# A change to a kernel

A Trainium2 kernel in Tile. Each change is traced through the code before it is run; then its result is given, and at the end why.

## The inputs

From the reference program:

~~~python
D_MODEL = 1024
BATCH = 1
SEQ = 512
DEPTH = 2
N_MIXERS = 2
N_S5_LAYERS = (DEPTH + 1) // 2
N_ATTN_LAYERS = DEPTH // 2
S5_GROUP = 16
S5_GROUPS = D_MODEL // S5_GROUP
S5_STATE = 64
S5_DT_MIN = 1e-3
S5_DT_MAX = 1e-1
S5_EIG_CLIP = -1e-4
ATTN_HEAD_DIM = 64
ATTN_HEADS = D_MODEL // (2 * ATTN_HEAD_DIM)
Q_BLOCK = 128
REL_BUCKETS = 32
REL_MAX_DIST = 128
D_FF = 2816
CONV_WIDTH = 3
NORM_EPS = 1e-6
SUBLN_EPS = 1e-5
kernel_name = "hybrid_s5_diffattn_convffn_encoder"
_drawn_inputs = setup_inputs
def setup_inputs(seed: int = 0) -> dict:
    key = jax.random.key(seed)
    ks = jax.random.split(key, 32)
    nA, nB = N_S5_LAYERS, N_ATTN_LAYERS
    G, P, C = S5_GROUPS, S5_STATE, S5_GROUP
    D, F, dh = D_MODEL, D_FF, ATTN_HEAD_DIM
    nrm = jax.random.normal
    f32 = jnp.float32
    lam_im_base = jnp.pi * jnp.arange(P, dtype=f32)
    return {
        "x": nrm(ks[0], (BATCH, SEQ, D), f32),
        "rel_bias": 0.5 * nrm(ks[1], (REL_BUCKETS, ATTN_HEADS), f32),
        "norm_mix_g": 1.0 + 0.02 * nrm(ks[2], (DEPTH, D), f32),
        "norm_ffn_g": 1.0 + 0.02 * nrm(ks[3], (DEPTH, D), f32),
        "final_norm_g": 1.0 + 0.02 * nrm(ks[4], (D,), f32),
        "s5_lambda_re": -0.5 + 0.01 * nrm(ks[5], (nA, 2, G, P), f32),
        "s5_lambda_im": lam_im_base + 0.01 * nrm(ks[6], (nA, 2, G, P), f32),
        "s5_log_step": jax.random.uniform(ks[7], (nA, 2, G), f32,
                                          minval=math.log(S5_DT_MIN), maxval=math.log(S5_DT_MAX)),
        "s5_b_re": nrm(ks[8], (nA, 2, G, P, C), f32) * (0.5 / C) ** 0.5,
        "s5_b_im": nrm(ks[9], (nA, 2, G, P, C), f32) * (0.5 / C) ** 0.5,
        "s5_c_re": nrm(ks[10], (nA, 2, G, C, P), f32) * (0.5 / P) ** 0.5,
        "s5_c_im": nrm(ks[11], (nA, 2, G, C, P), f32) * (0.5 / P) ** 0.5,
        "s5_d": nrm(ks[12], (nA, D), f32),
        "s5_glu_w": nrm(ks[13], (nA, D, D), f32) * D ** -0.5,
        "s5_glu_b": 0.01 * nrm(ks[14], (nA, D), f32),
        "attn_w_qkv": nrm(ks[15], (nB, D, 3 * D), f32) * D ** -0.5,
        "attn_lambda_q1": 0.1 * nrm(ks[16], (nB, dh), f32),
        "attn_lambda_k1": 0.1 * nrm(ks[17], (nB, dh), f32),
        "attn_lambda_q2": 0.1 * nrm(ks[18], (nB, dh), f32),
        "attn_lambda_k2": 0.1 * nrm(ks[19], (nB, dh), f32),
        "attn_subln_g": 1.0 + 0.02 * nrm(ks[20], (nB, 2 * dh), f32),
        "attn_w_o": nrm(ks[21], (nB, D, D), f32) * D ** -0.5,
        "ffn_w_up": nrm(ks[22], (DEPTH, D, 2 * F), f32) * D ** -0.5,
        "ffn_conv_w": nrm(ks[23], (DEPTH, CONV_WIDTH, 2 * F), f32) * CONV_WIDTH ** -0.5,
        "ffn_conv_b": 0.01 * nrm(ks[24], (DEPTH, 2 * F), f32),
        "ffn_w_down": nrm(ks[25], (DEPTH, F, D), f32) * F ** -0.5,
    }
def setup_inputs(seed=0):
    import zlib
    import numpy as np
    out = dict(_drawn_inputs(seed))
    spreads = {}
    factors = {'norm_ffn_g': 2.976,
     'final_norm_g': 24.284,
     's5_lambda_re': 200.0,
     's5_glu_b': 8.0,
     'attn_subln_g': 84.306,
     'ffn_conv_b': 4.931,
     's5_lambda_im': 24.32,
     's5_log_step': 25.515,
     's5_b_re': 33.728,
     's5_b_im': 33.56,
     's5_c_re': 33.704,
     's5_c_im': 33.4}
    for name, (base, spread) in spreads.items():
        noise = np.random.default_rng([zlib.crc32(name.encode()), seed]).standard_normal(out[name].shape)
        drawn = base * np.exp(spread * noise) if base else spread * noise
        out[name] = __import__('jax').numpy.asarray(drawn.astype(out[name].dtype))
    for name, factor in factors.items():
        out[name] = (out[name] * factor).astype(out[name].dtype)
    return out
~~~

## The kernel

This version passes the check below. Parts that the changes do not touch are left out, as marked.

~~~python
import math
from contextlib import ExitStack
import numpy as np
import concourse.bass as bass
import concourse.tile as tile
from concourse import mybir
from concourse._compat import with_exitstack
F32 = mybir.dt.float32
F32R = mybir.dt.float32r
I32 = mybir.dt.int32
AF = mybir.ActivationFunctionType
ALU = mybir.AluOpType
AX = mybir.AxisListType
PSUM = bass.MemoryType.PSUM
D = 1024
T = 512
NF = 22
LAMBDA_INIT = 0.8 - 0.6 * math.exp(-0.3 * 1)
EXP_C = [1.0 / math.factorial(k) for k in range(8)]
LOG2E = 1.4426950408889634
LN2_HI = 0.693359375
LN2_LO = -2.12194440e-4
MAGIC = 12582912.0
# ... lines 24 to 26 left out
PI_CLAMP = 3.1415925
C_GLUB, C_MIX1, C_FFN0, C_FFN1, C_FIN, C_CW, C_CB, C_SUB = 0, 8, 16, 24, 32, 40, 304, 392
NVEC = 393
@with_exitstack
def trunk(ctx, tc, xs, xt, sp, bx, cx, sv, vec, lamv, biasw, wglu, wup, wdn, wv, wqk, wo, out):
    nc = tc.nc
    V, S, G, PE, SY = nc.vector, nc.scalar, nc.gpsimd, nc.tensor, nc.sync
    def pool(name, bufs, side=None, space=None):
        kw = dict(name=name, bufs=bufs, reuse_waits="tile")
        if side:
            kw["side"] = side
        if space:
            kw["space"] = space
        return tc.alloc_tile_pool(**kw)
# ... lines 41 to 44 left out
    def arena(dt, shape, name):
        return ap_.tile(shape, dt, tag="A", name=name)
    u = hup.tile([128, 64, 64], F32, tag="hu", name="u")
    s5c = pool("s5c", 1, "left")
    spt = s5c.tile([128, 3, 64], F32, name="spt")
    sct = s5c.tile([128, 192], F32, name="sct")
    svt = s5c.tile([128, 64 + 16 + 16 + 128], F32, name="svt")
    ident = const.tile([128, 128], F32, name="ident")
    vect = const.tile([128, NVEC], F32, name="vect")
    izp = pool("iz", 1, "left")
    IZ = izp.tile([128, 64, 2, 2, 32], F32, name="IZ")
    syp = pool("syp", 4, "left")
    cpool = pool("cpool", 1, "right")
    cxt = cpool.tile([128, 2, 2048 + 16], F32, name="cxt")
    PR = cpool.tile([128, 8, 128], F32, name="PR")
    PI = cpool.tile([128, 8, 128], F32, name="PI")
# ... lines 61 to 76 left out
    ones = const.tile([128, 1], F32, name="ones")
    V.memset(ones, 1.0)
    warm = s5c.tile([128, 1], F32, name="warm")
    S.activation(warm, ones, AF.Sin)
    units = [(wglu[i], 2048) for i in range(4)]
    def ffn_units(l):
        us = [(wup[l, j], 2048) for j in range(12)]
        us += [(wdn[l, m], 1408) for m in range(8)]
        us += [(wup[l, j], 2048) for j in range(12, 22)]
        us += [(wdn[l, 8 + m], 1408) for m in range(8)]
        return us
# ... lines 88 to 92 left out
    class WStream:
        def __init__(self):
            self.raw, self.hl, self.nd, self.ns, self.cur = {}, {}, 0, 0, -1
        def dma(self):
            i = self.nd
            if i < len(units):
                src, n = units[i]
                r = self.rawp.tile([128, 2048], F32, tag="raw", name=f"raw{i}")
                SY.dma_start(out=r[:, 0:n], in_=src)
                self.raw[i] = r
                self.nd += 1
        def split(self, half, parts="hl", eng=V):
            i = self.ns
            if i >= len(units):
                return
            n = units[i][1]
            if half == 0 and "h" in parts:
                self.hl[i] = (
                    self.whl.tile([128, 2048], F32R, tag="hi", name=f"hi{i}"),
                    self.whl.tile([128, 2048], F32R, tag="lo", name=f"lo{i}"),
                )
            h0, h1 = (0, n // 256 * 128) if half == 0 else (n // 256 * 128, n)
            hi, lo = self.hl[i]
            if "h" in parts:
                S.activation(hi[:, h0:h1], self.raw[i][:, h0:h1], AF.Copy)
            if "l" in parts:
                eng.tensor_tensor(lo[:, h0:h1], self.raw[i][:, h0:h1], hi[:, h0:h1].bitcast(F32), op=ALU.subtract)
                if half == 1:
                    del self.raw[i]
                    self.ns += 1
        def start(self):
            self.cur += 1
            while self.nd < min(self.cur + 3, len(units)):
                self.dma()
            return self.hl.pop(self.cur)
    ws = WStream()
    def rsqrt(dst, src, tmp, iters=3, V=V):
        V.tensor_scalar(dst.bitcast(I32), src.bitcast(I32), -0.5, 1597463007.0, op0=ALU.mult, op1=ALU.add)
        for _ in range(iters):
            V.tensor_tensor(tmp, dst, dst, op=ALU.mult)
            if V is G:
                V.tensor_tensor(tmp, tmp, src, op=ALU.mult)
                V.tensor_scalar(tmp, tmp, -0.5, 1.5, op0=ALU.mult, op1=ALU.add)
                V.tensor_tensor(dst, dst, tmp, op=ALU.mult)
                continue
            V.scalar_tensor_tensor(tmp, tmp, -0.5, src, op0=ALU.mult, op1=ALU.mult)
            V.scalar_tensor_tensor(dst, tmp, 1.5, dst, op0=ALU.add, op1=ALU.mult)
    def chains(*gens):
        live = list(gens)
        while live:
            for g in list(live):
                try:
                    next(g)
                except StopIteration:
                    live.remove(g)
    psc = pool("psc", 1, space=PSUM)
    ps1 = pool("ps1", 1, space=PSUM)
    uf = u.rearrange("p g j -> p (g j)")
    nxt = [0]
    def tmp(n=64):
        o = nxt[0]
        nxt[0] += n
        assert nxt[0] <= 4096
        return tsc[:, o:o + n]
    ssp = ps1.tile([128, 512], F32, tag="k", name="ssp", bufs=2)
    def squares(i0, i1):
        for i in range(i0, i1):
            S.activation(sq[:, 1024 * i:1024 * i + 1024], uf[:, 1024 * i:1024 * i + 1024], AF.Square)
        for i in range(2 * i0, 2 * i1):
            PE.matmul(ssp, lhsT=bd, rhs=sq[:, 512 * i:512 * i + 512], start=(i == 0), stop=(i == 7))
    squares(0, 2)
    def gain(g0, g1):
        for gi in range(g0, g1):
            S.activation(u[:, gi], u[:, gi], AF.Copy, scale=gnu[:, gi:gi + 1])
    def ugain(c):
        ug = u[:, 8 * c:8 * c + 8]
        G.tensor_tensor(ug, ug, gnu[:, 8 * c:8 * c + 8].unsqueeze(2).to_broadcast([128, 8, 64]), op=ALU.mult)
    NGA = 40
    lre, lim, lst = spt[:, 0], spt[:, 1], spt[:, 2]
    def vexp(dst, z):
        n, r, p = tmp(), tmp(), tmp()
        V.tensor_scalar(z, z, -87.0, 88.0, op0=ALU.max, op1=ALU.min)
        yield
        V.tensor_scalar(n, z, LOG2E, MAGIC, op0=ALU.mult, op1=ALU.add)
        yield
        V.tensor_scalar(n, n, MAGIC, None, op0=ALU.subtract)
# ... lines 179 to 183 left out
        V.tensor_scalar(p, r, EXP_C[7], None, op0=ALU.mult)
# ... lines 185 to 188 left out
        V.tensor_scalar(r.bitcast(I32), n, 127.0, 8388608.0, op0=ALU.add, op1=ALU.mult)
        yield
        V.scalar_tensor_tensor(dst, p, 1.0, r, op0=ALU.add, op1=ALU.mult)
        yield
    step, mag, ang, nn, rr, sh, cs, sn, zz = (tmp() for _ in range(9))
    nr, den, q1, q2, q3, q4 = (tmp() for _ in range(6))
    def ch_den():
        V.tensor_scalar(lre, lre, -1e-4, None, op0=ALU.min)
        yield
        V.tensor_tensor(q1, lre, lre, op=ALU.mult)
        yield
        V.tensor_tensor(q2, lim, lim, op=ALU.mult)
        yield
        V.tensor_tensor(den, q1, q2, op=ALU.add)
        yield
        V.reciprocal(den, den)
        yield
    def ch_ang():
        V.tensor_tensor(ang, step, lim, op=ALU.mult)
# ... lines 208 to 210 left out
        V.tensor_scalar(nn, nn, MAGIC, None, op0=ALU.subtract)
# ... lines 212 to 219 left out
        S.activation(sh, rr, AF.Sin, scale=0.5)
# ... lines 221 to 225 left out
        V.tensor_tensor(cs, sh, sh, op=ALU.mult)
# ... lines 227 to 229 left out
    def ch_mag():
        V.tensor_tensor(zz, step, lre, op=ALU.mult)
        yield
        yield from vexp(mag, zz)
# ... lines 234 to 237 left out
    PRh = s5c.tile([128, 9, 64], F32, name="PRh")
    PIh = s5c.tile([128, 9, 64], F32, name="PIh")
# ... lines 240 to 245 left out
    def cmul(orr, oi, ar, ai, br, bi, n, alt=0, V=V):
        v = [m[:, 0:64 * n] for m in (gbuf if V is G else mbuf[4 * alt:4 * alt + 4])]
        if n > 1:
            v = [m.rearrange("p (k d) -> p k d", d=64) for m in v]
        V.tensor_tensor(v[0], ar, br, op=ALU.mult)
        yield
        V.tensor_tensor(v[1], ai, bi, op=ALU.mult)
        yield
        V.tensor_tensor(v[2], ar, bi, op=ALU.mult)
        yield
        V.tensor_tensor(v[3], ai, br, op=ALU.mult)
        yield
        V.tensor_tensor(orr, v[0], v[1], op=ALU.subtract)
        yield
        V.tensor_tensor(oi, v[2], v[3], op=ALU.add)
        yield
    def pk(k, n=1):
        if n == 1:
            return PRh[:, k], PIh[:, k]
        return [x[:, k:k + 1].to_broadcast([128, n, 64]) for x in (PRh, PIh)]
    def ch_f():
        V.tensor_scalar(nr, PRh[:, 1], -1.0, None, op0=ALU.add)
# ... lines 268 to 270 left out
        V.tensor_tensor(q1, nr, lre, op=ALU.mult)
# ... lines 272 to 274 left out
        V.tensor_tensor(q2, nr, lim, op=ALU.mult)
        yield
        V.tensor_tensor(q1, q1, q3, op=ALU.add)
        yield
        V.tensor_tensor(q4, q4, q2, op=ALU.subtract)
# ... lines 280 to 285 left out
    def ch_p():
        yield from cmul(*pk(2), *pk(1), *pk(1), 1, alt=1)
        yield from cmul(*pk(4), *pk(2), *pk(2), 1, alt=1)
    rst = s5c.tile([128, 64], F32, name="rst")
# ... lines 290 to 307 left out
    F = {}
    def ftab(g4):
        f = F[g4] = ps1.tile([128, 2, 2, 8, 16], F32, tag="F", name="F", bufs=2)
        for dr in range(2):
            for ti, tab in enumerate((FRh, FIh)):
                src = tab[64 * dr:64 * dr + 64, :, g4 * 16:g4 * 16 + 16]
                if dr == 0:
                    src = src[:, ::-1]
                for ri in range(2):
                    dst = f[64 * ri:64 * ri + 64, dr, ti]
                    sg = 1.0 if ri + ti == 0 else -1.0
                    if g4 + dr == 0:
                        V.tensor_scalar(dst, src, sg, None, op0=ALU.mult)
                    else:
                        S.mul(dst, src, sg)
                    yield
    def unorm(c):
        ub = u[:, 8 * c:8 * c + 8]
        G.tensor_tensor(ub, ub, rst.unsqueeze(1).to_broadcast([128, 8, 64]), op=ALU.mult)
    chains(ftab(0))
    chains(ftab(1))
# ... lines 329 to 338 left out
    KF = syp.tile([128, 64, 16], F32, tag="yy", name="KF")
    KB = syp.tile([128, 64, 16], F32, tag="yy", name="KB")
    Xb, Yb = (bxt[:, i].rearrange("p (d c) -> p d c", c=16) for i in range(2))
    X1, X2 = (cxt[:, i, 0:2048].rearrange("p (d c) -> p d c", c=16) for i in range(2))
    def bc(x, d0):
        return x[:, d0:d0 + 8].unsqueeze(2).to_broadcast([128, 8, 8, 16])
    def kbc(tab):
        return tab.rearrange("p k d -> p d k").unsqueeze(3).to_broadcast([128, 8, 8, 16])
    W = []
    def wbuild():
        for c in range(16):
# ... lines 350 to 352 left out
            d0 = dr * 64 + (2 * b4 + hf) * 8
            dst = W[b4][:, dr, hf * 8:hf * 8 + 8]
            w2 = (cpool if c % 2 or c < C0 else w2p).tile([128, 8, 8, 16], F32, tag="w2", name="w2", bufs=1)
            a1, a2 = PR[:, :, d0:d0 + 8], PI[:, :, d0:d0 + 8]
# ... lines 357 to 359 left out
            yield
            G.tensor_tensor(dst, bc(X1, d0), kbc(a1), op=ALU.mult)
            yield
            if c not in PC:
                G.tensor_tensor(dst, dst, w2, op=ALU.add)
            else:
                for i in range(2):
                    wa = ps2.tile([128, 4, 8, 16], F32, tag="yp", name="wa", bufs=6)
                    part = slice(4 * i, 4 * i + 4)
                    PE.matmul(wa, lhsT=ident, rhs=dst[:, part], start=True, stop=False)
                    PE.matmul(wa, lhsT=ident, rhs=w2[:, part], start=False, stop=True)
                    S.copy(dst[:, part], wa)
            yield
    def tables():
        for dr in range(2):
            for ri in range(2):
                for tab, src in ((PR, PRh), (PI, PIh)):
                    S.mul(tab[64 * ri:64 * ri + 64, :, 64 * dr:64 * dr + 64], src[64 * dr:64 * dr + 64, 1:9],
                          -1.0 if tab is PI and ri == 0 else 1.0)
                    yield
        for e in range(2):
            for dr in range(2):
                rows = slice(64 * dr, 64 * dr + 64)
                av, iv = (x[rows, 8].rearrange("p (r e) -> p r e", e=2)[:, :, e] for x in (PRh, PIh))
                for c0, src, sg in ((32 * dr, av, 1.0), (64 + 64 * dr, iv, 1.0), (96 + 64 * dr, iv, -1.0)):
                    S.mul(sct[64 * e:64 * e + 64, c0:c0 + 32], src, sg)
                    yield
    tgen = tables()
    wgen = wbuild()
    def in_mm(b, vts):
        p2, dr = divmod(b, 2)
        if b < 14:
            ips = psc.tile([128, 4, 2, 64], F32, tag="t", name="ips", bufs=1)
        else:
            ips = ps1.tile([128, 4, 2, 64], F32, tag="F", name="ips", bufs=2)
        for pl in range(4):
            for e in range(2):
                i = 2 * pl + e
                for ri in range(2):
                    PE.matmul(
                        ips[64 * e:64 * e + 64, pl, ri],
                        lhsT=vts[i // 4][:, i % 4, 64 * ri:64 * ri + 64],
                        rhs=u[:, p2 * 8 + i],
                        start=True,
                        stop=True,
                    )
        S.copy(IZ[:, :, dr, :, p2 * 4:p2 * 4 + 4], ips.rearrange("p r i j -> p j i r"))
    def kt(p2, kq):
        ktp = ps1.tile([128, 2, 2, 128], F32, tag="k", name="ktp", bufs=2)
        for dr in range(2):
            for q in range(2):
                PE.transpose(ktp[:, dr, q], kq[:, dr, q], ident)
        for dr, kk in ((0, KF), (1, KB)):
            S.copy(
                kk[:, p2 * 8:p2 * 8 + 8].rearrange("p (q i) c -> p q i c", q=2),
                ktp[:, dr].rearrange("p q (i c) -> p q i c", c=32)[:, :, :, 0:16],
            )
    vtt, kqs = {}, {}
    def vmul(b):
        p2, dr = divmod(b, 2)
        fl = (p2 % 2) * 8
        vb = vs.tile([128, 8, 8, 16], F32, tag="vb", name="vb", bufs=4)
        V.tensor_tensor(vb, bc(Xb, dr * 64 + p2 * 8), kbc(F[p2 // 2][:, dr, 0, :, fl:fl + 8]), op=ALU.mult)
        return vb
    def vmul2(b, vb):
        p2, dr = divmod(b, 2)
        fl = (p2 % 2) * 8
        vb2 = ps1.tile([128, 8, 8, 16], F32, tag="vb2", name="vb2", bufs=1)
        tab = kbc(F[p2 // 2][:, dr, 1, :, fl:fl + 8])
        if b < 15:
            V.tensor_tensor(vb2, bc(Yb, dr * 64 + p2 * 8), tab, op=ALU.mult)
            V_next(b)
            V.tensor_tensor(vb, vb, vb2, op=ALU.add)
        else:
            kfix(6)
            for q in range(2):
                part = slice(4 * q, 4 * q + 4)
                V.tensor_tensor(vb2[:, part], bc(Yb, dr * 64 + p2 * 8)[:, part], tab[:, part], op=ALU.mult)
                V.tensor_tensor(vb[:, part], vb[:, part], vb2[:, part], op=ALU.add)
    def kfix(p2):
        kq, kp = kqs[p2], kpst.pop(p2)
        for q in range(2):
            V.scalar_tensor_tensor(kq[:, 0, q, 112:128], dmask, dq[:, 2 * p2 + q:2 * p2 + q + 1], kp[:, 0, q, 112:128],
                                   op0=ALU.mult, op1=ALU.add)
        V.tensor_tensor(kq[:, 0, :, 112:128], kq[:, 0, :, 112:128], kp[:, 1, :, 0:16], op=ALU.add)
    WOPS = {5: 6, 6: 6, 9: 12}
    acc = [s5c.tile([128, 2, 32], F32, name=f"acc{i}") for i in range(2)]
    cft, prd = [], []
    def scan_tables():
        for dr in range(2):
            scn = psc.tile([128, 4, 2, 2, 32], F32, tag="st"[dr], name=f"scn{dr}", bufs=1)
            cft.append(scn[:, 0])
            prd.append(scn[:, 1])
            S.copy(cft[dr][:, 0], sct[:, 32 * dr:32 * dr + 32].unsqueeze(1).to_broadcast([128, 2, 32]))
            S.copy(cft[dr][:, 1], sct[:, 64 + 64 * dr:128 + 64 * dr].rearrange("p (i r) -> p i r", i=2)[:, ::-1])
    EV = ((11, 'w', 8), (12, 'w', 9), (22, 'w', 10), (23, 'i', 0), (24, 'i', 1), (25, 'i', 2), (26, 'i', 3), (30, 'w', 11),
          (34, 'f', 0), (34, 'b', 0), (35, 'f', 1), (35, 'b', 1), (36, 'w', 12), (37, 'f', 2), (37, 'b', 2), (38, 'f', 3),
# ... lines 457 to 462 left out
    def V_next(b):
        nonlocal vnext
        if b % 2 == 1 and b > 1:
            kfix(b // 2 - 1)
        vnext = vmul(b + 1)
    for b in range(16):
        p2, dr = divmod(b, 2)
        if b < 16:
            d0 = dr * 64 + p2 * 8
            vb = vnext
            vmul2(b, vb)
            vtt[b] = []
        for q in range(2):
            if b < 16:
                last = b == 15 and q == 1
                vtp = (ps1.tile([128, 8, 128], F32, tag="vb2", name="vtp", bufs=1)[:, 0:4] if last else
                       psc.tile([128, 4, 128], F32, tag="s", name="vtp", bufs=1))
                for i in range(4):
                    PE.transpose(vtp[:, i], vb[:, q * 4 + i].rearrange("p k c -> p (k c)"), ident)
                vt = vs.tile([128, 4, 128], F32, tag="vt", name="vt", bufs=4)
                (V.tensor_copy if last else S.copy)(vt, vtp)
                vtt[b].append(vt)
            if q == 0 and 0 < b < 15:
                in_mm(b - 1, vtt.pop(b - 1))
        if b == 15:
            for _ in tgen:
                pass
            scan_tables()
            in_mm(14, vtt.pop(14))
            in_mm(15, vtt.pop(15))
        if b < 16:
            if dr == 0:
                kps = ps1.tile([128, 2, 2, 128], F32, tag="k", name="kps", bufs=2)
                kpst[p2] = kps
            for q in range(2):
                for i in range(4):
                    dg = d0 + q * 4 + i
                    PE.matmul(
                        kps[32 * i:32 * i + 32, dr, q],
# ... lines 502 to 507 left out
            if dr == 1:
                kq = vs.tile([128, 2, 2, 128], F32, tag="kq", name="kq", bufs=2)
                S.copy(kq, kps)
                kqs[p2] = kq
            if b in (3, 7):
                fgen = ftab(2 + b // 7)
            for _ in range(4):
                next(fgen, None)
            for _ in range((0, 4, 4, 2, 2, 2, 0, 0, 2, 2, 2, 2, 2, 2)[b] if b < 14 else 0):
                next(tgen, None)
        if dr == 1 and p2 > 0:
            kt(p2 - 1, kqs.pop(p2 - 1))
        for _ in range(WOPS.get(b, 0)):
            next(wgen)
    def toeplitz():
        kfix(7)
        kt(7, kqs.pop(7))
        vs.release()
        ps1.release()
        tp = pool("tp", 1, "left")
        TT = tp.tile([128, 8, 64, 16], F32, name="TT")
        for t in range(8):
            SY.dma_start(out=TT[0:16 * (t + 1), t], in_=KF[16 * (7 - t):128])
            if t < 7:
                SY.dma_start(out=TT[16 * (t + 1):128, t], in_=KB[16:16 * (8 - t)])
        return tp, TT, pool("ps2", 1, space=PSUM), pool("w2p", 1, "right")
    yb = {}
    def intra(bk):
        yp = ps2.tile([128, 4, 8, 16], F32, tag="yp", name="yp", bufs=6)
        yb[bk] = yp
        for pl in range(4):
            for e in range(2):
                gi = (bk * 4 + pl) * 2 + e
                PE.matmul(yp[64 * e:64 * e + 64, pl], lhsT=u[:, gi], rhs=TT[:, :, gi], start=(pl == 0), stop=False,
                          skip_group_check=True)
    ASIDE = (6, 7)
    St = syp.tile([128, 8, 2, 2, 32], F32, tag="yy", name="St")
    V.memset(St[:, 0], 0.0)
    def out_half(bk, half, dr):
        yp = yb[bk]
        j0 = 32 * half
        for pl in range(4):
            pr = bk * 4 + pl
            for e in range(2):
                gl = (pr % 8) * 2 + e
                r0 = 64 * e + j0
                PE.matmul(yp[r0:r0 + 32, pl], lhsT=IZ[:, j0:j0 + 32, dr, e, pr], rhs=W[pr // 8][:, dr, gl],
                          start=False, stop=True, skip_group_check=True, tile_position=(0, r0))
    S.activation(warm, ones, AF.Gelu_apprx_tanh)
    def states(St, b8, dr, lo=0, hi=8):
        for e in range(2):
            for ri in range(2):
                src = St[64 * e:64 * e + 64, lo:hi, dr, ri]
                if dr == 0:
                    dst = IZ[64 * ri:64 * ri + 64, b8 + lo:b8 + hi, dr, e]
                else:
                    dst = IZ[64 * ri:64 * ri + 64, 64 - b8 - hi:64 - b8 - lo, dr, e]
                    src = src[:, ::-1]
                (V.tensor_copy if b8 == 56 and dr == 1 else S.copy)(dst, src)
    def wchunk():
        for _ in range(3):
            next(wgen)
    plan = {}
    for at_s, kind, bk in EV:
        f = {"w": wchunk, "i": lambda bk=bk: intra(bk), "y": lambda bk=bk: S.copy(ys[:, bk - 6], yb.pop(bk)), "f": lambda bk=bk: out_half(bk, 0, 0),
             "b": lambda bk=bk: out_half(bk, 1, 1)}[kind]
        plan.setdefault(at_s, []).append(f)
    for s in range(64):
        sl = s % 8
        if s == 2:
            tp, TT, ps2, w2p = toeplitz()
        if s == 16:
            ys = syp.tile([128, 2, 4, 8, 16], F32, tag="yy", name="ys")
        for f in plan.get(s, ()):
            f()
        cur = St[:, sl]
        if s < 63:
            if sl == 7:
                Sn = syp.tile([128, 8, 2, 2, 32], F32, tag="yy", name="St")
                nx = Sn[:, 0]
            else:
                Sn = St
                nx = St[:, sl + 1]
            for dr in range(2):
                V.tensor_tensor(prd[dr], cur[:, dr].unsqueeze(1).to_broadcast([128, 2, 2, 32]), cft[dr], op=ALU.mult)
            for dr in range(2):
                j = s if dr == 0 else 63 - s
                V.tensor_tensor(acc[dr], prd[dr][:, 0], IZ[:, j, dr], op=ALU.add)
            for dr in range(2):
                V.tensor_tensor(nx[:, dr], prd[dr][:, 1, ::-1], acc[dr], op=ALU.add)
        if s == 61:
            for dr in range(2):
                states(St, 56, dr, 0, 6)
        if sl == 7:
            for dr in range(2):
                states(St, s - 7, dr, 6 if s == 63 else 0)
            St = Sn
    tp.release()
    w2p.release()
    cpool.release()
    ws.rawp = pool("raw", 2, "right")
    ws.whl = pool("whl", 2, "right")
    ws.dma()
    ws.dma()
    gx = [None, None]
    def ghl(m):
        i = (m % 4) * 2 + m // 4
        t = gx[i // 4]
        return t[:, i % 4, 0], t[:, i % 4, 1]
    Yt = {}
    def out_fin(bk):
        if bk in ASIDE:
            yb[bk] = ps2.tile([128, 4, 8, 16], F32, tag="yp", name="yp", bufs=6)
        yp = yb[bk]
        for pl in range(4):
            pr = bk * 4 + pl
            for dr in range(2):
                for e in range(2):
                    j0 = 32 * (1 - dr)
                    r0 = 64 * e + j0
                    PE.matmul(yp[r0:r0 + 32, pl], lhsT=IZ[:, j0:j0 + 32, dr, e, pr],
                              rhs=W[pr // 8][:, dr, (pr % 8) * 2 + e], start=bk in ASIDE and pl == 0, stop=True,
                              skip_group_check=True, tile_position=(0, r0))
        if bk % 2 == 0:
            Yt[bk // 2] = syp.tile([128, 8, 8, 16], F32, tag="yy", name="Y")
        y = yb.pop(bk)
        if bk in ASIDE:
            V.tensor_tensor(ys[:, bk - 6], y, ys[:, bk - 6], op=ALU.add)
            y = ys[:, bk - 6]
        S.activation(Yt[bk // 2][:, :, (bk % 2) * 4:(bk % 2) * 4 + 4], y.rearrange("p r t c -> p t r c"),
                     AF.Gelu_apprx_tanh)
    def chan(blk):
        Y = Yt.pop(blk)
        if gx[blk // 2] is None:
            gx[blk // 2] = arena(F32R, [128, 4, 2, 512], f"gx{blk}")
        g = gx[blk // 2][:, 2 * (blk % 2):2 * (blk % 2) + 2].rearrange("p e i (j t) -> p i e j t", t=8)
        for hf in range(2):
            tr = ps2.tile([128, 2, 64, 4], F32, tag="yp", name="tr", bufs=6)
            for t in range(4):
                PE.transpose(tr[:, :, :, t].rearrange("p e j -> p (e j)"),
                             Y[:, 4 * hf + t].rearrange("p r c -> p (r c)"), ident)
            for e in range(2):
                ghi, glo = (g[:, i, e, :, 4 * hf:4 * hf + 4] for i in range(2))
                (S.copy if hf == 0 else V.tensor_copy)(ghi, tr[:, e])
                V.tensor_tensor(glo, tr[:, e], ghi.bitcast(F32), op=ALU.subtract)
    ws.split(0, eng=G)
    ws.split(1, eng=G)
    for blk in range(4):
        out_fin(2 * blk)
        out_fin(2 * blk + 1)
        if blk > 0:
            chan(blk - 1)
    chan(3)
    h = hup.tile([128, 8, 512], F32, tag="hu", name="h")
    for i in range(2):
        SY.dma_start(out=h[:, 4 * i:4 * i + 4], in_=xt[:, 2048 * i:2048 * i + 2048].rearrange("p (m t) -> p m t", t=512))
    ps2.release()
    psc.release()
    syp.release()
    izp.release()
    s5c.release()
    xnp = pool("xnp", 1, "left")
    wk = pool("wk", 1, "left")
    xhi = xnp.tile([128, 8, 512], F32R, name="xhi")
    xlo = xnp.tile([128, 8, 512], F32R, name="xlo")
    psd = [None]
    def mm3(ps, wh, wl, xh, xl, first, last):
        PE.matmul(ps, lhsT=wh, rhs=xh, start=first, stop=False)
        PE.matmul(ps, lhsT=wh, rhs=xl, start=False, stop=False)
        PE.matmul(ps, lhsT=wl, rhs=xh, start=False, stop=last)
    ssum = [None]
    pend = []
    def settle():
        for f in pend:
            f()
        pend.clear()
    def norm_part(m, gcol, first, split=True):
# ... lines 685 to 690 left out
        sqt = wk.tile([128, 512], F32, tag="sqt", name="sqt", bufs=2)
        S.activation(sqt, h[:, m], AF.Square)
        if first:
            ssum[0] = wk.tile([128, 512], F32, tag="ssum", name="ssum", bufs=1)
            G.tensor_copy(ssum[0], sqt)
        else:
            G.tensor_tensor(ssum[0], ssum[0], sqt, op=ALU.add)
    def rstd_stat(src, n, eps, V=V):
        st = psd[0].tile([128, 512], F32, tag="aux", name="st", bufs=1)
        for q in range(4):
            PE.matmul(st[:, q:q + 1], lhsT=src[:, 128 * q:128 * q + 128], rhs=ones, start=True, stop=True)
        t3 = wk.tile([128, 3, 4], F32, tag="t3", name="t3", bufs=2)
        if V is G:
            S.activation(t3[:, 0], st[:, 0:4], AF.Copy, bias=eps, scale=1.0 / n)
        else:
            V.tensor_scalar(t3[:, 0], st[:, 0:4], 1.0 / n, eps, op0=ALU.mult, op1=ALU.add)
        rsqrt(t3[:, 1], t3[:, 0], t3[:, 2], V=V)
        return t3[:, 1]
    def rstd_bcast(rt, n):
        rp = psd[0].tile([128, 512], F32, tag="aux", name="rp", bufs=1)
        for q in range(4):
            PE.matmul(rp[:, 128 * q:128 * q + 128], lhsT=rt[:, q:q + 1].to_broadcast([128, 128]), rhs=ident,
                      start=True, stop=True)
        rb = wk.tile([128, 512], F32, tag="rb" if n == D else "ssum", name="rb", bufs=1)
        S.copy(rb, rp)
        return rb
    psd[0] = pool("ps3", 1, space=PSUM)
    gl = pool("glu", 1, "left")
    lamt = gl.tile([128, 4, 64], F32, name="lamt")
    S.dma_start(out=lamt, in_=lamv)
    lt = gl.tile([128, 2, 64], F32, name="lt")
    lsum = gl.tile([128, 4], F32, name="lsum")
    for i in range(2):
        V.tensor_tensor(lt[:, i], lamt[:, 2 * i], lamt[:, 2 * i + 1], op=ALU.mult)
        V.tensor_reduce(lsum[:, i:i + 1], lt[:, i], axis=AX.X, op=ALU.add)
    S.activation(lsum[:, 2:4], lsum[:, 0:2], AF.Exp)
    nlam = const.tile([128, 1], F32, name="nlam")
    V.tensor_tensor(nlam, lsum[:, 3:4], lsum[:, 2:3], op=ALU.subtract)
    V.tensor_scalar(nlam, nlam, -LAMBDA_INIT, None, op0=ALU.add)
    gsub = const.tile([128, 1], F32, name="gsub")
    V.tensor_scalar(gsub, vect[:, C_SUB:C_SUB + 1], 1.0 - LAMBDA_INIT, None, op0=ALU.mult)
    hb = gl.tile([128, 8], F32, name="hb")
    V.tensor_scalar(hb, vect[:, C_GLUB:C_GLUB + 8], 0.5, None, op0=ALU.mult)
    korder = [0, 4, 1, 5, 2, 6, 3, 7]
    gsum = []
    def gate_sum(m):
        gsum.append(gl.tile([128, 512], F32, tag="gs", name="gs", bufs=2))
        G.tensor_tensor(gsum[-1], *(x.bitcast(F32) for x in ghl(m)), op=ALU.add)
    gate_sum(0)
    for un in range(4):
        wh, wl = ws.start()
        if un == 0:
            ws.split(0, "h")
        for ml in range(2):
            m = 2 * un + ml
            gs = gsum.pop()
            if m < 7:
                gate_sum(m + 1)
            ps = psd[0].tile([128, 512], F32, tag="mm", name="ps", bufs=6)
            for ki, k in enumerate(korder):
                ghi, glo = ghl(k)
                o = (ml * 8 + k) * 128
                mm3(ps, wh[:, o:o + 128], wl[:, o:o + 128], ghi, glo, ki == 0, ki == 7)
            th = gl.tile([128, 512], F32, tag="th", name="th", bufs=2)
# ... lines 755 to 763 left out
    def ffn(l, next_gcol):
        fp = pool(f"ffn{l}", 1, "left")
        tpb = [fp.tile([128, 514], F32, name=f"tpb{i}") for i in range(4)]
# ... lines 767 to 772 left out
        def evac(j, gv, ps):
            tb = tpb[state["nt"] % 4]
            state["nt"] += 1
            c = gv * NF + j
            cw = [vect[:, C_CW + (l * 3 + i) * 44 + c:C_CW + (l * 3 + i) * 44 + c + 1] for i in range(3)]
            cb = vect[:, C_CB + l * 44 + c:C_CB + l * 44 + c + 1]
            V.tensor_tensor(tb[:, 1:513], ps, state["rb"], op=ALU.mult)
            acc = fp.tile([128, 512], F32, tag="acc", name="acc", bufs=4)
            S.activation(acc, tb[:, 1:513], AF.Identity, bias=cb, scale=cw[1])
            flush()
            later.append(lambda: conv(j, gv, tb, cw, acc))
        def conv(j, gv, tb, cw, acc):
            V.scalar_tensor_tensor(acc, tb[:, 0:512], cw[0], acc, op0=ALU.mult, op1=ALU.add)
            V.scalar_tensor_tensor(acc, tb[:, 2:514], cw[2], acc, op0=ALU.mult, op1=ALU.add)
            if gv == 0:
                S.activation(acc, acc, AF.Silu)
                state["gate"] = acc
                return
            a0 = state["gate"]
            if j % 4 == 0:
                state["slot"] = arena(F32R, [128, 4, 2, 512], f"act{l}_{j}")
            hi, lo = (state["slot"][:, j % 4, i] for i in range(2))
            V.tensor_tensor(a0, a0, acc, op=ALU.mult)
            S.activation(hi, a0, AF.Copy)
            later.append(lambda: V.tensor_tensor(lo, a0, hi.bitcast(F32), op=ALU.subtract))
            acts[j] = (hi, lo)
        def flush():
            todo = later[:]
            later.clear()
            for f in todo:
                f()
        def upmm(w, gv, k, ps):
            o = (gv * 8 + k) * 128
            mm3(ps, w[0][:, o:o + 128], w[1][:, o:o + 128], xhi[:, k], xlo[:, k], k == 0, k == 7)
        def up(j):
            w = ws.start()
            if j == 0:
                ws.split(0)
                pss = [psd[0].tile([128, 512], F32, tag="mm", name="ps", bufs=6) for _ in range(2)]
# ... lines 812 to 824 left out
            for gv in range(2):
                ws.split(gv, "h")
                ps = psd[0].tile([128, 512], F32, tag="mm", name="ps", bufs=6)
                for k in range(8):
                    upmm(w, gv, k, ps)
                    if j == 1 and gv == 0 and k == 5:
                        ws.split(0, "l")
                        pss, rt = state["first"]
# ... lines 833 to 838 left out
        def down(hf):
            flush()
            for m in range(8 if hf == 0 or l == 0 else 6):
# ... lines 842 to 846 left out
                ps = psd[0].tile([128, 512], F32, tag="mm", name="ps", bufs=6)
# ... lines 848 to 850 left out
                V.tensor_tensor(h[:, m], ps, h[:, m], op=ALU.add)
                if hf == 1 and l == 0:
                    norm_part(m, next_gcol, m == 0)
                elif hf == 1:
                    norm_part(m, next_gcol, m == 0, False)
                    S.activation(hg[:, m], h[:, m], AF.Copy, scale=vect[:, next_gcol + m:next_gcol + m + 1])
        def finish():
            w = {}
            st = psd[0].tile([128, 512], F32, tag="aux", name="st", bufs=1)
            sq = {}
            gc = [vect[:, next_gcol + m:next_gcol + m + 1] for m in range(8)]
            def stat(c, src, first, last):
                for q in range(2 * c, 2 * c + 2):
                    PE.matmul(st[:, q:q + 1], lhsT=src(q), rhs=ones, start=first and q == 0, stop=last,
                              skip_group_check=True)
            def newton(c):
                stat(c, lambda q: sq[c][:, 128 * (q % 2):128 * (q % 2) + 128], False, True)
                t3 = sq["t", c] = wk.tile([128, 3, 4], F32, tag="t3", name="t3", bufs=2)[:, :, 0:2]
                V.tensor_scalar(t3[:, 0], st[:, 2 * c:2 * c + 2], 1.0 / D, 1e-6, op0=ALU.mult, op1=ALU.add)
                rsqrt(t3[:, 1], t3[:, 0], t3[:, 2])
            def scale(c):
                cs = slice(256 * c, 256 * c + 256)
                rp = psd[0].tile([128, 512], F32, tag="mm", name="rp", bufs=6)[:, 0:256]
                for q in range(2):
                    PE.matmul(rp[:, 128 * q:128 * q + 128], lhsT=sq["t", c][:, 1, q:q + 1].to_broadcast([128, 128]),
                              rhs=ident, start=True, stop=True)
                if c == 0:
                    rb = wk.tile([128, 512], F32, tag="rb", name="rb", bufs=1)[:, 0:256]
                    S.copy(rb, rp)
                for m in (0, 1, 5, 2, 3, 6, 4, 7) if c == 0 else range(8):
                    if m == 7:
                        V.scalar_tensor_tensor(hg[:, m, cs], h[:, m, cs], gc[m], rp, op0=ALU.mult, op1=ALU.mult)
                    elif c == 0 and m in (5, 6):
                        G.tensor_tensor(hg[:, m, cs], hg[:, m, cs], rb, op=ALU.mult)
                    else:
                        V.tensor_tensor(hg[:, m, cs], hg[:, m, cs], rp, op=ALU.mult)
                for i, (a, b) in enumerate(((0, 2), (2, 4), (4, 6), (6, 7), (7, 8)) if c else ((0, 2), (2, 4), (4, 6), (6, 8))):
                    (S if c and i % 2 else SY).dma_start(out=outv[:, a:b, cs], in_=hg[:, a:b, cs])
            for c in range(2):
                cs = slice(256 * c, 256 * c + 256)
                for m in (6, 7):
# ... lines 892 to 898 left out
                    ps = psd[0].tile([128, 512], F32, tag="mm", name="ps", bufs=6)[:, 0:256]
                    for k in range(11):
                        ah, al = acts[11 + k]
                        mm3(ps, wh[:, k * 128:k * 128 + 128], wl[:, k * 128:k * 128 + 128], ah[:, cs], al[:, cs],
                            k == 0, k == 10)
                        if m == 7 and k == 8:
                            stat(c, lambda q: ssum[0][:, 128 * q:128 * q + 128], True, False)
                        if c == 1 and m == 6 and k == 4:
                            newton(0)
                        if c == 1 and m == 7 and k == 4:
                            scale(0)
                    V.tensor_tensor(h[:, m, cs], ps, h[:, m, cs], op=ALU.add)
                    sq[c] = wk.tile([128, 512], F32, tag="sqt", name="sqt", bufs=2)[:, 0:256]
# ... lines 912 to 929 left out
    at = pool("attn", 1, "left")
    psd[0] = pool("ps4", 1, space=PSUM)
    def bank(tag, name):
        return psd[0].tile([128, 512], F32, tag=tag, name=name, bufs={"sc": 3, "tr": 1, "pj": 2, "pv": 1, "aux": 1}[tag])
    vsl = [arena(F32R, [128, 4, 2, 512], f"v{i}") for i in range(2)]
    for eh in range(2):
        vps = [bank(t, "vps") for t in (("sc", "sc", "sc", "tr"), ("pj", "pj", "pv", "sc"))[eh]]
        for un in range(4):
# ... lines 938 to 948 left out
            if eh == 0 and un == 1:
                rtok = rstd_stat(ssum[0], D, 1e-6)
                rtk = const.tile([128, 4], F32, name="rtk")
                V.tensor_copy(rtk, rtok)
            if eh == 0 and un == 2:
                rbt = rstd_bcast(rtk, D)
        for q in range(4):
            hi, lo = vsl[eh][:, q, 0], vsl[eh][:, q, 1]
            S.activation(hi, vps[q], AF.Copy, scale=rtk[:, q:q + 1])
            V.scalar_tensor_tensor(lo, vps[q], rtk[:, q:q + 1], hi.bitcast(F32), op0=ALU.mult, op1=ALU.subtract)
    qk = {}
    post = []
    hold = []
    lows = []
    def lower():
        for f in lows:
            f()
        lows.clear()
    def flush():
        for f in post:
            f()
        post[:] = hold
        hold.clear()
    def proj(hd, which):
        st = {}
        def evac(ps):
            if which == 0:
                qk[hd] = at.tile([128, 5, 512], F32R, tag="qk", name="qkt", bufs=2)
            tq = wk.tile([128, 512], F32, tag="sqt", name="tq", bufs=2)
            V.scalar_tensor_tensor(tq, ps, 0.125 if which == 0 else 1.0, rbt, op0=ALU.mult, op1=ALU.mult)
            t = qk[hd]
            rows = (slice(0, 64), slice(64, 128))
            for c in range(2):
                S.activation(t[rows[c], 2 * which + c], tq[rows[c]], AF.Copy)
            def low():
                for c in range(2):
                    V.tensor_tensor(t[rows[1 - c], c] if which == 0 else t[rows[c], 4], tq[rows[c]],
                                    t[rows[c], 2 * which + c].bitcast(F32), op=ALU.subtract)
            lows.append(low)
# ... lines 988 to 990 left out
        def part(k0):
            def f():
                if k0 == 0:
                    st["w"] = ws.start()
                    st["ps"] = bank("pj", "pj")
                if k0 % 4 == 0:
                    ws.split(k0 // 4, eng=G)
                wh, wl = st["w"]
                for k in range(k0, k0 + 2):
                    mm3(st["ps"], wh[:, k * 128:k * 128 + 128], wl[:, k * 128:k * 128 + 128], xhi[:, k], xlo[:, k],
                        k == 0, k == 7)
                if k0 == 6:
                    post.append(lambda: evac(st["ps"]))
            return f
        return [part(k0) for k0 in (0, 2, 4, 6)]
    ot = {}
    wop = {}
    def owt(hf, m):
        un = 2 * hf + m // 4
        if un not in wop:
            wop[un] = ws.start()
        return wop[un]
    def osum(hf, m, ps, ks):
        wh, wl = owt(hf, m)
        for k in ks:
            o = ((m % 4) * 4 + k) * 128
            mm3(ps, wh[:, o:o + 128], wl[:, o:o + 128], ot[hf][:, k, 0], ot[hf][:, k, 1], k == 0, k == 3)
    def oadd(hf, m, ps, first=False):
        V.tensor_tensor(h[:, m], ps, h[:, m], op=ALU.add)
        if hf == 1:
            norm_part(m, C_FFN1, first)
    def ofull(hf, m):
        def f():
            ps = bank("pj", "po")
            osum(hf, m, ps, range(4))
            oadd(hf, m, ps)
            if m % 2 == 0:
                ws.split(m % 4 // 2, eng=G)
        return f
    sc, mxs, pds, biases = {}, {}, {}, {}
    def load_bias(hd):
        biases[hd] = at.tile([128, 896], F32, tag="bias", name="bias", bufs=2)
        SY.dma_start(out=biases[hd], in_=biasw[hd])
    def scores(i):
        hd, q = divmod(i, 4)
        t = qk[hd]
        mx = mxs[i] = at.tile([128, 8], F32, tag="mx", name="mx", bufs=4)
# ... lines 1038 to 1044 left out
        for c in range(2):
            s = at.tile([128, 512], F32, tag=f"s{c}", name="s", bufs=3 - c)
# ... lines 1047 to 1050 left out
    def expo(i):
        mx = mxs[i]
        for c in range(2):
            S.activation(sc[i][c], sc[i][c], AF.Exp, bias=mx[:, 2 + c:3 + c], accum_out=mx[:, 4 + c:5 + c])
    def norm1(i):
        mx = mxs[i]
        V.reciprocal(mx[:, 6:8], mx[:, 4:6])
        V.tensor_tensor(mx[:, 7:8], mx[:, 7:8], nlam, op=ALU.mult)
        S.activation(sc[i][1], sc[i][1], AF.Copy, scale=mx[:, 7:8])
    def norm2(i):
        s0, s1 = sc.pop(i)
        V.scalar_tensor_tensor(s0, s0, mxs.pop(i)[:, 6:7], s1, op0=ALU.mult, op1=ALU.add)
        pds[i] = s0
    ptt = arena(F32R, [128, 4, 2, 512], "pt")
    def transp(i):
        pd = pds.pop(i)
        q = i % 4
        ps = bank("tr", "ptp").rearrange("p (k t) -> p k t", t=128)
        for kt in range(4):
            PE.transpose(ps[:, kt], pd[:, 128 * kt:128 * kt + 128], ident)
        hi, lo = ptt[:, :, 0, 128 * q:128 * q + 128], ptt[:, :, 1, 128 * q:128 * q + 128]
        S.activation(hi, ps, AF.Copy)
        return lambda: V.tensor_tensor(lo, ps, hi.bitcast(F32), op=ALU.subtract)
    pvs = {}
    def pv(hd):
        ps = bank("pv", "pvp")
        for kt in range(4):
            c0 = 128 * (hd % 4)
            vh, vl = (vsl[hd // 4][:, kt, i, c0:c0 + 128] for i in range(2))
            mm3(ps, vh, vl, ptt[:, kt, 0], ptt[:, kt, 1], kt == 0, kt == 3)
        sqt = wk.tile([128, 512], F32, tag="sqt", name="sqt", bufs=2)
        S.activation(sqt, ps, AF.Square)
        pvs[hd] = (ps, sqt)
    def sub1(hd, eng=G):
        pvs[hd] += (rstd_stat(pvs[hd][1], 128, 1e-5, eng),)
    def sub2(hd):
        ps, _, rt = pvs.pop(hd)
        rb = rstd_bcast(rt, 128)
        pvs[hd] = (ps, rb)
    def sub3(hd):
        ps, rb = pvs.pop(hd)
        tq = wk.tile([128, 512], F32, tag="sqt", name="tq", bufs=2)
        V.scalar_tensor_tensor(tq, ps, gsub, rb, op0=ALU.mult, op1=ALU.mult)
        if hd % 4 == 0:
            ot[hd // 4] = arena(F32R, [128, 4, 2, 512], f"o{hd}")
        o = ot[hd // 4]
        S.activation(o[:, hd % 4, 0], tq, AF.Copy)
        post.insert(0, lambda: V.tensor_tensor(o[:, hd % 4, 1], tq, o[:, hd % 4, 0].bitcast(F32), op=ALU.subtract))
# ... lines 1099 to 1110 left out
    def fl(n=1):
        for _ in range(n):
            if fill:
                fill.pop()()
    fl(6)
    for i in range(32):
        hd, q = divmod(i, 4)
        if q == 0 and 0 < hd < 7:
            load_bias(hd + 1)
        if i >= 9 and q == 1:
            sub3((i - 9) // 4)
        if i >= 1:
            norm1(i - 1)
        scores(i)
        lower()
        late = i >= 6 and i % 4 == 2
        lo = transp(i - 2) if i >= 2 and not late else None
        if late:
# ... lines 1129 to 1147 left out
    def part(m, tag, ks=range(3)):
        if m not in pp:
            pp[m] = bank(tag, "po")
        osum(1, m, pp[m], ks)
# ... lines 1152 to 1190 left out
    hg = fin.tile([128, 8, 512], F32, name="hg")
# ... lines 1192 to 1202 left out
def _buckets():
    rel = np.arange(-511, 512)
    n = np.abs(rel)
    nf = np.maximum(n, 1).astype(np.float32)
    large = 8 + (np.log(nf / np.float32(8)) / np.float32(math.log(128 / 8)) * np.float32(8)).astype(np.int32)
    large = np.minimum(large, 15)
    return np.where(rel > 0, 16, 0) + np.where(n < 8, n, large)
def _layout(i):
# ... lines 1211 to 1216 left out
    def dgp(v):
        return v.reshape(2, 2, 32, 64).transpose(0, 3, 2, 1).reshape(128, 64)
    ls = np.broadcast_to(a["s5_log_step"][0][:, :, None], (2, 64, 64))
    r["sp"] = f(np.stack([dgp(a["s5_lambda_re"][0]), dgp(a["s5_lambda_im"][0]), dgp(ls)], 1))
    def bl(v):
        return v.reshape(2, 2, 32, 64, 16).transpose(3, 0, 2, 1, 4).reshape(64, 2048)
    def cl(v):
        return v.reshape(2, 2, 32, 16, 64).transpose(4, 0, 2, 1, 3).reshape(64, 2048)
# ... lines 1225 to 1233 left out
    sv[:, 0:64] = np.tile(gn, (8, 1))
# ... lines 1235 to 1243 left out
    def cols(v):
        return v.reshape(-1, 128).T
# ... lines 1246 to 1273 left out
_ORDER = ["xs", "xt", "sp", "bx", "cx", "sv", "vec", "lamv", "biasw", "wglu", "wup", "wdn", "wv", "wqk", "wo"]
def kernel(**inputs):
    import concourse.bacc as _bacc
    from concourse.bass_utils import run_bass_kernel_spmd as _run
    arrays = _layout(inputs)
    nc = _bacc.Bacc("TRN2", target_bir_lowering=False, num_devices=1)
    args = [nc.dram_tensor(n, arrays[n].shape, F32, kind="ExternalInput").ap() for n in _ORDER]
    o = nc.dram_tensor("out", (128, 4096), F32, kind="ExternalOutput").ap()
    with tile.TileContext(nc) as tc:
        trunk(tc, *args, o)
    r = _run(nc, [arrays], core_ids=[0])
    y = np.asarray(r.results[0]["out"])
    return np.ascontiguousarray(y.reshape(128, 8, 512).transpose(2, 1, 0).reshape(1, T, D))
~~~

## The check

Each version is built for the chip and then run in the instruction-level simulator with its race detector on. The run must end, and the outputs must be finite and agree with the reference within bounds. A version can fail by a data race, a semaphore race, a deadlock, NaN or inf, wrong values, a read of memory that it has not written, or a refusal by the build. The simulator fills memory that was never written with NaN and refuses most reads of bytes that still belong to an earlier tile. Tile gives a tile its slot at its first write; tiles of one tag take their slots in the order in which the code first writes them, while other ready work may be reordered; a deadlock over slots is found when the kernel is built. The race detector takes semaphore waits and drains, with what follows from them, as order. Queue order serves between TensorE's matmuls and transposes, except in the row-tile case below; on another engine it does not order a compute instruction's write after an earlier compute instruction's read, whatever the distance. It also counts as data races, when nothing orders them, two engines on one PSUM bank and 32-partition quadrant, reads included; two matmuls from different row tiles of one tiling mode into one bank and quadrant; and two Pool instructions in which different Q7 cores both read or both write the same 16 partitions, the cores being counted from each operand's start partition. A wait on an engine's compute instruction covers its earlier compute instructions. Most reads of SBUF or PSUM bytes last written under another tensor's name are refused, padding included.

## Change 1, to the kernel above

~~~diff
--- before.py
+++ after.py
@@ -403,7 +403,8 @@
                         start=True,
                         stop=True,
                     )
-        S.copy(IZ[:, :, dr, :, p2 * 4:p2 * 4 + 4], ips.rearrange("p r i j -> p j i r"))
+        for j0, j1 in ((32, 64), (0, 32)) if b == 15 else ((0, 64),):
+            S.copy(IZ[:, j0:j1, dr, :, p2 * 4:p2 * 4 + 4], ips[:, :, :, j0:j1].rearrange("p r i j -> p j i r"))
     def kt(p2, kq):
         ktp = ps1.tile([128, 2, 2, 128], F32, tag="k", name="ktp", bufs=2)
         for dr in range(2):
@@ -480,7 +481,11 @@
                 for i in range(4):
                     PE.transpose(vtp[:, i], vb[:, q * 4 + i].rearrange("p k c -> p (k c)"), ident)
                 vt = vs.tile([128, 4, 128], F32, tag="vt", name="vt", bufs=4)
-                (V.tensor_copy if last else S.copy)(vt, vtp)
+                if last:
+                    S.copy(vt[:, 0:2], vtp[:, 0:2])
+                    V.tensor_copy(vt[:, 2:4], vtp[:, 2:4])
+                else:
+                    S.copy(vt, vtp)
                 vtt[b].append(vt)
             if q == 0 and 0 < b < 15:
                 in_mm(b - 1, vtt.pop(b - 1))
@@ -554,7 +559,8 @@
                 PE.matmul(yp[r0:r0 + 32, pl], lhsT=IZ[:, j0:j0 + 32, dr, e, pr], rhs=W[pr // 8][:, dr, gl],
                           start=False, stop=True, skip_group_check=True, tile_position=(0, r0))
     S.activation(warm, ones, AF.Gelu_apprx_tanh)
-    def states(St, b8, dr, lo=0, hi=8):
+    LS = 4
+    def states(St, b8, dr, lo, hi, eng):
         for e in range(2):
             for ri in range(2):
                 src = St[64 * e:64 * e + 64, lo:hi, dr, ri]
@@ -563,7 +569,7 @@
                 else:
                     dst = IZ[64 * ri:64 * ri + 64, 64 - b8 - hi:64 - b8 - lo, dr, e]
                     src = src[:, ::-1]
-                (V.tensor_copy if b8 == 56 and dr == 1 else S.copy)(dst, src)
+                (V.tensor_copy if eng is V else S.copy)(dst, src)
     def wchunk():
         for _ in range(3):
             next(wgen)
@@ -588,19 +594,25 @@
             else:
                 Sn = St
                 nx = St[:, sl + 1]
-            for dr in range(2):
+            if s == 0:
+                V.tensor_copy(nx[:, 0], IZ[:, 0, 0])
+                V.tensor_tensor(prd[0], nx[:, 0].unsqueeze(1).to_broadcast([128, 2, 2, 32]), cft[0], op=ALU.mult)
+                V.tensor_tensor(acc[0], prd[0][:, 0], IZ[:, 1, 0], op=ALU.add)
+                V.tensor_copy(nx[:, 1], IZ[:, 63, 1])
+                continue
+            for dr in range(1 if s == 1 else 0, 2):
                 V.tensor_tensor(prd[dr], cur[:, dr].unsqueeze(1).to_broadcast([128, 2, 2, 32]), cft[dr], op=ALU.mult)
-            for dr in range(2):
+            for dr in range(1 if s == 1 else 0, 2):
                 j = s if dr == 0 else 63 - s
                 V.tensor_tensor(acc[dr], prd[dr][:, 0], IZ[:, j, dr], op=ALU.add)
             for dr in range(2):
                 V.tensor_tensor(nx[:, dr], prd[dr][:, 1, ::-1], acc[dr], op=ALU.add)
-        if s == 61:
+        if s == 59:
             for dr in range(2):
-                states(St, 56, dr, 0, 6)
+                states(St, 56, dr, 0, LS, S)
         if sl == 7:
             for dr in range(2):
-                states(St, s - 7, dr, 6 if s == 63 else 0)
+                states(St, s - 7, dr, LS if s == 63 else 0, 8, V if s == 63 and dr == 1 else S)
             St = Sn
     tp.release()
     w2p.release()
@@ -617,7 +629,7 @@
     Yt = {}
     def out_fin(bk):
         if bk in ASIDE:
-            yb[bk] = ps2.tile([128, 4, 8, 16], F32, tag="yp", name="yp", bufs=6)
+            yb[bk] = psc.tile([128, 4, 8, 16], F32, tag="st"[bk - 6], name="yf", bufs=1)
         yp = yb[bk]
         for pl in range(4):
             pr = bk * 4 + pl
@@ -652,12 +664,13 @@
                 V.tensor_tensor(glo, tr[:, e], ghi.bitcast(F32), op=ALU.subtract)
     ws.split(0, eng=G)
     ws.split(1, eng=G)
-    for blk in range(4):
-        out_fin(2 * blk)
-        out_fin(2 * blk + 1)
-        if blk > 0:
-            chan(blk - 1)
-    chan(3)
+    border = (3, 0, 1, 2)
+    for i in range(4):
+        for bk in range(2):
+            out_fin(2 * border[i] + bk)
+        if i > 0:
+            chan(border[i - 1])
+    chan(border[3])
     h = hup.tile([128, 8, 512], F32, tag="hu", name="h")
     for i in range(2):
         SY.dma_start(out=h[:, 4 * i:4 * i + 4], in_=xt[:, 2048 * i:2048 * i + 2048].rearrange("p (m t) -> p m t", t=512))
@@ -731,7 +744,7 @@
     V.tensor_scalar(gsub, vect[:, C_SUB:C_SUB + 1], 1.0 - LAMBDA_INIT, None, op0=ALU.mult)
     hb = gl.tile([128, 8], F32, name="hb")
     V.tensor_scalar(hb, vect[:, C_GLUB:C_GLUB + 8], 0.5, None, op0=ALU.mult)
-    korder = [0, 4, 1, 5, 2, 6, 3, 7]
+    korder = [k for b in border for k in (b, b + 4)]
     gsum = []
     def gate_sum(m):
         gsum.append(gl.tile([128, 512], F32, tag="gs", name="gs", bufs=2))
~~~

### Trace

1. The diff, hunk by hunk.
   - `in_mm`: for b = 15 the copy of `ips` (PSUM, tag "F") into `IZ` becomes two, j 32:64 then 0:32.
   - Last `vtp` to `vt`: one Vector copy becomes a Scalar copy of 0:2 and a Vector copy of 2:4, from one PSUM tile (tag "vb2").
   - `states`: explicit `lo`, `hi`, `eng`; `LS = 4`.
   - Scan: s = 0 is specialised and ends in `continue`. s = 1 skips dr = 0 of `prd` and `acc`. The early store moves from s = 61 to s = 59.
   - `out_fin`: banks 6 and 7 take psc tags "s" and "t" instead of ps2 "yp".
   - Block order becomes (3, 0, 1, 2), and `korder` is derived from it.

2. `in_mm` split. `ips` is [128,4,2,64], and `ips[:, :, :, j0:j1]` rearranged to "p j i r" is [128,32,2,4]. The destination `IZ[:, j0:j1, 1, :, 28:32]` is [128,32,2,4] as well. The two ranges cover 0:64. For b other than 15 the tuple is `((0, 64),)`, the old copy. All is Scalar reading PSUM and writing SBUF fp32, which is legal.

3. Split `vt` copy. `vtp` is the first four of eight [128]-column pieces, 4·128·4 = 2048 bytes, one bank. Can `S.copy(vt[:, 0:2], vtp[:, 0:2])` and `V.tensor_copy(vt[:, 2:4], vtp[:, 2:4])` read one bank together? The Trainium skill's PSUM page calls even read against read on one bank and quadrant a collision. Tile orders any same-bank pair of two engines inside one tensor, whether the columns overlap or not, and both views are of the same tile. The two reads are therefore serialised. The effect is lost overlap, not a race.

4. Readers and slot of that `vt`. It is `vt` number 31 (b = 15, q = 1) with four slots. Numbers 28 to 31 are live, and number 27 was popped by `in_mm(13, ...)` at b = 14. `in_mm(15)` reads `vts[i // 4][:, i % 4]`, so pieces 0 and 1 come from Scalar and 2 and 3 from Vector. Every piece is written, and the matmuls depend on both writers. The second writer is a different engine from the first, but the dependency tracking covers each accessor of the tile.

5. Scan, s = 0 by hand. Originally `St[:, 0]` = 0 gave prd = 0, acc[0] = IZ[:,0,0], acc[1] = IZ[:,63,1], and `nx` equal to those. The new code copies exactly these into `nx[:, 0]` and `nx[:, 1]`, each [128,2,32]. It then forms `prd[0]` from `nx[:, 0]`, the state that s = 1 would call `cur[:, 0]`, and `acc[0] = prd[0][:, 0] + IZ[:, 1, 0]`, where s = 1 has j = 1. Each of these operations has at most one PSUM input.

6. s = 1. `range(1, 2)` computes dr = 1 only: prd[1] from `cur[:, 1]`, acc[1] with j = 62. The last loop uses `prd[0][:, 1, ::-1]` and `acc[0]` left by s = 0, untouched between. `Sn = St` was set at s = 0 and `cur = St[:, 1]`. From s = 2 both directions run. Does `continue` skip something needed? At s = 0, sl = 0 and s is not 59, and `plan` has already run above, so nothing is skipped.

7. Are zeros for slot 0 still there? `V.memset(St[:, 0], 0.0)` remains, and `states(St, 0, dr, 0, 8, S)` at s = 7 reads slots 0 to 7, with slot 7 written at s = 6. This closes.

8. Early store at s = 59. sl = 3, and the block holds states 56..63. Slots 0:4 were written by s = 55 (slot 0 of the new tile), 56, 57 and 58. For dr = 0 the destination is IZ j 56:60; inputs 56..59 have been read by s = 59. For dr = 1 the destination is j 4:8 and the inputs read at s = 56..59 are 7, 6, 5, 4. No unread input is overwritten, and the write-after-read across Vector and Scalar is tracked.

9. Final store at s = 63, lo = 4, hi = 8. dr = 0 writes 60:64, dr = 1 writes 0:4. Slot 7 was written at s = 62. With step 8 the union is 56:64 and 0:8, without a gap. Middle trip s = 31: lo = 0, hi = 8, b8 = 24, dr = 1 destination 32:40, engine Scalar. Calls match the signature with six arguments everywhere.

10. `yf` in psc. [128,4,8,16] fp32 is 2048 bytes, one bank. Tags "s" and "t" last held `scn0` and `scn1`, whose last accesses are at s = 62, before `out_fin(6)`. Nothing after needs `cft` or `prd`, so the wait for release is met. `psc.release()` comes after all uses of `yf`.

11. Written bits in `yf`. The old bits could be set by transposes. For pl = 0 the four matmuls go to r0 = 32, 96 (dr 0) and 0, 64 (dr 1), each with start=True. Each quadrant is cleared exactly once, at its first matmul, and pl 1..3 then overwrite on clear bits. All 128 partitions and 512 columns are written before `V.tensor_tensor(ys[:, bk - 6], y, ys[:, bk - 6])`. That add has one PSUM input and one SBUF input. The positions are column tiles with row 0, so no row-tile conflict arises.

12. Slots of "yp" (6). In `out_fin(6)` and `(7)` none is requested. Banks 0..5 may be live; `out_fin(0)` and `(1)` free two before `chan(3)` asks for its `tr` tiles. Slots come from the free pool, so `chan(3)` gets them without `out_fin(2)`. Demand on this tag falls relative to the old order.

13. Slots of "yy" (4). Live at the loop are the last `St` and `ys`. `ys` is now released after bank 7, sooner than before. Yt[3] enters where Yt[0] did, and then Yt[0] with `chan(3)` following. At most two or three `Y` tiles live at once. No cycle.

14. Arena tag "A". The allocation of `W` is in an unprinted part. If W shares it, `chan(3)` asks for gx[1] after banks 6, 7, 0, 1 have finished W[3] and W[0]; `chan(0)` asks for gx[0] after W[1] too. The first request formerly came after W[0] and W[1]. The count freed at each request is no smaller.

15. Order of K. `ghl(m)` uses i = (m % 4)·2 + m // 4, so block b supplies m = b and b + 4. `korder` becomes [3, 7, 0, 4, 1, 5, 2, 6], a permutation of 0..7. `ki == 0` starts and `ki == 7` stops. `gate_sum(0)` reads gx[0], already filled by `chan(0)`. Only fp32 summation order changes.

16. Weighing. No step ends in a fault. The riskiest new access is the pair of Scalar and Vector reads of one `vtp` bank, closed by Tile's same-bank serialisation within a tensor. Next is slot supply under the new block order, closed by `out_fin(0)` and `(1)` preceding `chan(3)`. The forecast is that the version passes.

Verdict before the run: it passes the check (chance of passing: 88 in 100).

### Result

The version passed the check. It also gave the right result on a Trainium2 chip.

## Why change 1 passed

A near version deadlocked:

~~~text
DeadlockException: Deadlock detected!
Tile yp_1999 (needed by I-2000, InstMatmult from kernel.py::640) is waiting for a slot of tag 'yp' (without tag= or offset=, a tile's tag is its name) of pool 'ps2' (bufs=6); all of that tag's slots are held by yp_1435, yp_1459, yp_1474, yp_1489, yp_1789, yp_1876.
Tile raw3_2340 (needed by I-2341, InstDMACopy from kernel.py::101) is waiting for a slot of tag 'raw' of pool 'raw' (bufs=2); all of that tag's slots are held by raw1_1991, raw2_2257.
If the tiles on a line above must be live at the same time, raise bufs= for their tag or give some of them another tag.
  line 1295, in kernel: with tile.TileContext(nc) as tc:
~~~

From that version to this one:

~~~diff
--- before.py
+++ after.py
@@ -630,5 +630,5 @@
     def out_fin(bk):
         if bk in ASIDE:
-            yb[bk] = ps2.tile([128, 4, 8, 16], F32, tag="yp", name="yp", bufs=6)
+            yb[bk] = psc.tile([128, 4, 8, 16], F32, tag="st"[bk - 6], name="yf", bufs=1)
         yp = yb[bk]
         for pl in range(4):
~~~

The easiest place to break was slot supply for tag "yp" (`bufs=6`). The new order `border = (3, 0, 1, 2)` calls `out_fin(6)` first, when `yb` still holds banks 0 to 5: banks 6 and 7 were already copied out to `ys` by the "y" events, and the other six wait for their final matmuls and Gelu.

The near version asked ps2 for a seventh tile there. The message agrees: yp_1999, needed by an InstMatmult, waits while six yp tiles hold every slot. Likely cycle: the Gelu of bank 6 is the first write of `Yt[3]`, tag "yy". `Yt[0]` has the same tag and comes later in code order, so the Gelu of bank 0, which would free a "yp" slot, stays behind it. The raw3 line is likely a consequence.

The rule, from the check's text and the message: tiles of a tag are first written in code order, and a slot comes free only when its holder's uses finish. The passing kernel had the same "yp" request, but `out_fin(0)` and `out_fin(1)` ran before it and freed slots. This version keeps the new order and takes psc tags "s" and "t", whose last tiles, `scn0` and `scn1`, end with the scan at s = 62. `chan(3)` requests its "yp" tiles only after banks 0 and 1 are done.

The trace in hindsight. The forecast was right. Steps 10 and 12 decided it: psc slots are free after the scan, and `out_fin(6)` and `(7)` request no "yp" slot while six may be live. Neither traces the "yy" order that would tie `Yt[0]` behind `Yt[3]`.

Step 14 is false in "The count freed at each request is no smaller". The first `gx` request comes after two W blocks in both versions. The second came after four (`chan(2)`) and now comes after three (`chan(0)`). That step also rests on left-out arena lines. The build settles that both the arena and "yy" suffice, and the race detector reported nothing on the split `vtp` reads.

To carry over. When a loop over blocks is reordered, list for each tile tag which holders are still live at the first new request, and whether the work that frees them writes another tag's tile that must come later in code order.
